# A change to a kernel

A Trainium2 kernel in Tile for eight cores. Each change is traced through the code before it is run; then its result is given, and at the end why.

## The inputs

From the reference program:

~~~python
D_MODEL = 1024
BATCH = 1
SEQ = 512
DEPTH = 2
F32 = jnp.float32
CTX_LEN = 256
GRID_W = 64
BRANCH_WIDTH = D_MODEL // 2
N_BRANCH = 3
POOL_GROUPS = 4
POOL_WINDOWS = (2, 4, 8, 16)
POOL_WIDTH = BRANCH_WIDTH
POOL_GDIM = POOL_WIDTH // POOL_GROUPS
M_HEADS = 4
M_HDIM = BRANCH_WIDTH // M_HEADS
M_WIDTH = M_HEADS * M_HDIM
M_CHUNK = 128
A_HDIM = 64
A_Q_HEADS = BRANCH_WIDTH // A_HDIM
A_KV_HEADS = A_Q_HEADS // 4
A_GROUP = A_Q_HEADS // A_KV_HEADS
A_Q_WIDTH = A_Q_HEADS * A_HDIM
A_KV_WIDTH = A_KV_HEADS * A_HDIM
WINDOW = 128
A_BLOCK = 128
ROPE_BASE = 10000.0
ROPE_PAIRS = A_HDIM // 4
D_FF = ((8 * D_MODEL + 3 * 256 - 1) // (3 * 256)) * 256
SPLIT_SIZES = (POOL_WIDTH, M_WIDTH, M_WIDTH, M_WIDTH, M_WIDTH, 2 * M_HEADS, 2 * M_HEADS,
               A_Q_WIDTH, A_KV_WIDTH, A_KV_WIDTH, N_BRANCH * D_MODEL)
IN_WIDTH = sum(SPLIT_SIZES)
DN_ALPHA = (2 * DEPTH) ** 0.25
DN_BETA = (8 * DEPTH) ** -0.25
LN_EPS = 1e-5
_drawn_inputs = setup_float32
def setup_float32(seed: int = 0) -> dict:
    key = jax.random.key(0)
    ks = jax.random.split(key, 24)
    L = DEPTH
    def nrm(k, shape, s):
        return jax.random.normal(k, shape, F32) * s
    return {
        'x': nrm(ks[0], (BATCH, SEQ, D_MODEL), 1.0),
        'c': nrm(ks[1], (BATCH, D_MODEL), 1.0),
        'ctx': nrm(ks[2], (BATCH, CTX_LEN, D_MODEL), 1.0),
        'c_ctx': nrm(ks[3], (D_MODEL,), 1.0),
        'w_mod': nrm(ks[4], (L, D_MODEL, 6 * D_MODEL), 0.5 * D_MODEL ** -0.5),
        'b_mod': nrm(ks[5], (L, 6 * D_MODEL), 0.01),
        'w_in': nrm(ks[6], (L, D_MODEL, IN_WIDTH), D_MODEL ** -0.5),
        'pool_w': nrm(ks[7], (L, POOL_GROUPS, POOL_GDIM, POOL_GDIM), POOL_GDIM ** -0.5),
        'pool_scale': 1.0 + nrm(ks[8], (L, POOL_WIDTH), 0.02),
        'm_b_i': nrm(ks[9], (L, 2, M_HEADS), 0.1),
        'm_b_f': jnp.linspace(3.0, 6.0, M_HEADS, dtype=F32) + nrm(ks[10], (L, 2, M_HEADS), 0.1),
        'm_norm_w': 1.0 + nrm(ks[11], (L, M_WIDTH), 0.02),
        'attn_sink': nrm(ks[12], (L, A_KV_HEADS, A_GROUP), 0.5),
        'w_branch': nrm(ks[13], (L, N_BRANCH, BRANCH_WIDTH, D_MODEL), BRANCH_WIDTH ** -0.5),
        'w_out': nrm(ks[14], (L, D_MODEL, D_MODEL), DN_BETA * D_MODEL ** -0.5),
        'ln1_g': 1.0 + nrm(ks[15], (L, D_MODEL), 0.02),
        'ln1_b': nrm(ks[16], (L, D_MODEL), 0.02),
        'ln2_g': 1.0 + nrm(ks[17], (L, D_MODEL), 0.02),
        'ln2_b': nrm(ks[18], (L, D_MODEL), 0.02),
        'w_ffn_gate': nrm(ks[19], (L, D_MODEL, D_FF), D_MODEL ** -0.5),
        'w_ffn_up': nrm(ks[20], (L, D_MODEL, D_FF), D_MODEL ** -0.5),
        'w_ffn_down': nrm(ks[21], (L, D_FF, D_MODEL), DN_BETA * D_FF ** -0.5),
    }
def setup_float32(seed=0):
    import zlib
    import numpy as np
    out = dict(_drawn_inputs(seed))
    spreads = {}
    factors = {'ctx': 3.78,
     'c_ctx': 3.193,
     'b_mod': 8.0,
     'pool_scale': 37.85,
     'm_b_i': 25.349,
     'm_norm_w': 60.675,
     'attn_sink': 64.0}
    for name, (base, spread) in spreads.items():
        noise = np.random.default_rng([zlib.crc32(name.encode()), seed]).standard_normal(out[name].shape)
        drawn = base * np.exp(spread * noise) if base else spread * noise
        out[name] = __import__('jax').numpy.asarray(drawn.astype(out[name].dtype))
    for name, factor in factors.items():
        out[name] = (out[name] * factor).astype(out[name].dtype)
    return out
def setup_inputs():
    return {k: jnp.asarray(v).astype(jnp.bfloat16) for k, v in setup_float32(0).items()}
~~~

## The kernel

This version passes the check below. Parts that the changes do not touch are left out, as marked.

~~~python
import numpy as np
import ml_dtypes
import concourse.bass as bass
from concourse import mybir
CORES = ("core_a", "core_b", "hbm")
F32 = mybir.dt.float32
BF = mybir.dt.bfloat16
A = mybir.AluOpType
AF = mybir.ActivationFunctionType
ALPHA = 4.0 ** 0.25
EPS = 1e-5
GROUP = [list(range(8))]
NEG = -1.0e30
def input_shard_spec():
    return {
        "x": (None, CORES, None),
        "ctx": (None, CORES, None),
        "w_branch": (None, None, None, CORES),
        "w_out": (None, None, CORES),
        "w_ffn_gate": (None, None, CORES),
        "w_ffn_up": (None, None, CORES),
        "w_ffn_down": (None, None, CORES),
    }
def _bf(a):
    return np.ascontiguousarray(np.asarray(a, dtype=np.float32).astype(ml_dtypes.bfloat16))
def _tables():
# ... lines 27 to 54 left out
    col = np.tile(np.arange(64), 8)
# ... lines 56 to 61 left out
    t["rope"] = _bf(np.concatenate([np.tile(cos, (2, 1)), np.tile(sin, (2, 1))], axis=1))
    bands = np.zeros((8, 128, 5 * 128))
    for r in range(8):
        w = (2, 4, 8, 16)[r // 2]
        T = 384
        P = np.zeros((T, T))
# ... lines 68 to 109 left out
def kernel(tc, ins, outs):
    nc = tc.nc
    V, S, PE, G, SP = nc.vector, nc.scalar, nc.tensor, nc.gpsimd, nc.sync
# ... lines 113 to 125 left out
    ):
        def ps(shape=(128, 512), dt=F32):
            return psA.tile(list(shape), dt, name="ps", tag="ps")
        def pf(shape=(128, 512), dt=F32):
            return psF.tile(list(shape), dt, name="pf", tag="pf")
        def p2b(shape=(128, 512), dt=F32):
            return psB.tile(list(shape), dt, name="p2b", tag="sp2")
        def slot(s, k):
            d = STR[s]
            g, c = divmod(k, d["nd"])
            h, c = divmod(c, d["nd"] // 2)
            return h * 4 + c * d["ng"] + g
        STR = {
# ... lines 139 to 141 left out
        c2 = sp_.tile([128, 8, 2], BF, name="c2")
        SP.dma_start(out=c2[:, :, 0], in_=ins["c"][0].rearrange("(p j) -> p j", p=128))
        SP.dma_start(out=c2[:, :, 1], in_=ins["c_ctx"].rearrange("(p j) -> p j", p=128))
        def load_mod(l, c0, nb, tags):
            ws = []
            jn = 8 // len(tags)
            src = ins["w_mod"][l].rearrange("(p j) c -> p j c", p=128)
            for i, tag in enumerate(tags):
                w = ap_.tile([128, jn, nb * 128], BF, name=f"wmod{l}_{c0}_{i}", tag=tag)
                ws.append(w)
            b = wp.tile([1, nb * 128], BF, name=f"bmod{l}_{c0}", tag="bm4" if nb == 4 else "bm")
            return ws, b, src, l, c0, nb
        def fetch_mod(t):
            ws, b, src, l, c0, nb = t
            jn = 8 // len(ws)
            for i, w in enumerate(ws):
                hold(w)
                SP.dma_start(out=w[:], in_=src[:, i * jn:(i + 1) * jn, bass.ds(pid * (nb * 128) + c0, nb * 128)])
            SP.dma_start(out=b[:], in_=ins["b_mod"][l:l + 1, bass.ds(pid * (nb * 128) + c0, nb * 128)])
        HOLD = [None]
        def hold(t):
            if HOLD[0] is not None:
                v = t[0:1]
                while len(v.shape) > 2:
                    v = v[:, 0]
                V.tensor_copy(v[:, 0:1], HOLD[0])
        xin = {}
        def load_x(s, nm, eng):
            d = STR[s]
            t = ap_.tile([128, d["F"]], BF, name=f"xin{s}", tag=f"xb{s}")
            for g in range(d["ng"]):
                eng.dma_start(out=t[g * d["tn"]:(g + 1) * d["tn"], :], in_=ins[nm][0][:, g * d["F"]:(g + 1) * d["F"]])
            xin[s] = t
        av = cp.tile([128, 256], F32, name="av")
        cbf = cp.tile([128, 576], BF, name="cbf")
        load_x("x", "x", S)
        S.dma_start(out=av[:], in_=tb["av"][:, :])
# ... lines 179 to 181 left out
        S.dma_start(out=cbf[:], in_=tb["cbf"][:, :])
        IDB, SWAP, MPREV, MNEXT, SEL = (cbf[:, 0:128], cbf[:, 128:256], cbf[:, 256:384], cbf[:, 384:512], cbf[:, 512:576])
        cf = cp.tile([128, 5 * 128 + 76], F32, name="cf")
        IDF, JF, TRIF, TRIB, ONES = (cf[:, i * 128:(i + 1) * 128] for i in range(5))
        I38, PM = cf[0:38, 640:678], cf[0:38, 678:716]
        STR["x"]["AV"], STR["c"]["AV"] = av[:, 0:128], av[:, 128:256]
        def win_parts(l):
            w = {}
            wr = ins["w_in"][l].rearrange("(k p) c -> p k c", p=128)
            h, kv = pid // 2, pid // 4
            def part(nm, pieces):
                t = wp.tile([128, 8, sum(n for _, n in pieces)], BF, name=f"{nm}_{l}", tag=nm)
                o = 0
                hold(t)
                for off, n in pieces:
                    SP.dma_start(out=t[:, :, o:o + n], in_=wr[:, :, off if isinstance(off, slice) else bass.ds(off, n)])
                    o += n
                w[nm] = t
            def first():
                part("wA", [(pid * 64, 64), (kv * 64 + 3216, 64), (h * 128 + 1536, 128), (slice(2560, 2576), 16)])
                b16 = wp.tile([128, 16], BF, name=f"b16{l}")
                SP.dma_start(out=b16[:, 0:8], in_=ins["m_b_i"][l].flatten().unsqueeze(0).to_broadcast([128, 8]))
                SP.dma_start(out=b16[:, 8:16], in_=ins["m_b_f"][l].flatten().unsqueeze(0).to_broadcast([128, 8]))
                w["b16"] = b16
                nsk = wp.tile([1, 1], BF, name=f"nsk{l}")
                SP.dma_start(out=nsk[:], in_=ins["attn_sink"][l].flatten().unsqueeze(0)[:, bass.ds(pid, 1)])
                w["sink"] = nsk
                part("wQK", [(pid * 64 + 2576, 64), (kv * 64 + 3088, 64)])
            def second():
                part("wK", [(h * 128 + 1024, 128)])
                part("wQO", [(h * 128 + 512, 128), (h * 128 + 2048, 128)])
            def third():
                part("wG", [(pid * 128 + 3344 + i * 1024, 128) for i in range(3)])
            return w, first, second, third
        T_ = {}
        def load_tables(names):
# ... lines 218 to 223 left out
            ):
                if nm not in names:
                    continue
                T_[nm] = cp.tile(shape, dt, name=nm)
                hold(T_[nm])
                SP.dma_start(out=T_[nm][:], in_=src)
        def load_mid(l, w):
            wb = ins["w_branch"][l]
            def ld(nm, shape, src, rows=slice(0, 128)):
                t = wp.tile(shape, BF, name=f"{nm}_{l}", tag=nm)
                hold(t[rows])
                SP.dma_start(out=t[rows], in_=src)
                w[nm] = t
            ld("pw", [128, 4, 128], ins["pool_w"][l].rearrange("g c d -> c g d"))
            sc4 = wp.tile([128, 8], BF, name=f"sc4_{l}", tag="sc4")
            hold(sc4)
            SP.dma_start(out=sc4[:, 0:4], in_=ins["pool_scale"][l].rearrange("(g p) -> p g", p=128))
            SP.dma_start(out=sc4[:, 4:8], in_=ins["m_norm_w"][l].rearrange("(g p) -> p g", p=128))
            w["sc4"] = sc4
            ld("w0r", [128, 4, 128], wb[0].rearrange("(h p) c -> p h c", p=128))
            ld("w1", [128, 4, 128], wb[1].rearrange("(h p) c -> p h c", p=128))
            ld("w2", [128, 8, 128], wb[2].rearrange("(h p) c -> p h c", p=64), slice(64, 128))
            ld("wo", [128, 8, 128], ins["w_out"][l].rearrange("(h p) c -> p h c", p=128))
        def load_ln(l, w):
            for nm in ("ln1_g", "ln1_b", "ln2_g", "ln2_b"):
                for s in ("x", "c") if l == 0 else ("x",):
                    d = STR[s]
                    t = wp.tile([128, d["F"]], BF, name=f"{nm}{s}_{l}", tag=nm + s)
                    hold(t)
                    for g in range(d["ng"]):
                        SP.dma_start(out=t[g * d["tn"]:(g + 1) * d["tn"], :], in_=ins[nm][l:l + 1, g * d["F"]:(g + 1) * d["F"]].to_broadcast([d["tn"], d["F"]]))
                    w[nm + s] = t
        def prep_mid(l, w, after):
            sc4f = wp.tile([128, 8], F32, name=f"sc4f_{l}", tag="sc4f")
            V.tensor_copy(sc4f[0:1, 0:1], after)
            V.tensor_copy(sc4f[:], w["sc4"][:])
            w1s = wp.tile([128, 4, 128], BF, name=f"w1s_{l}", tag="w1s")
            w0s = wp.tile([128, 4, 128], BF, name=f"w0s_{l}", tag="w0s")
            for g in range(4):
                V.tensor_scalar(w1s[:, g, :], w["w1"][:, g, :], sc4f[:, 4 + g:5 + g], 0.5, A.mult, A.mult)
                V.tensor_scalar(w0s[:, g, :], w["w0r"][:, g, :], sc4f[:, g:g + 1], None, A.mult)
            pT = pf((128, 512), BF)
            for g in range(4):
                PE.transpose(pT[:, g * 128:(g + 1) * 128], w["pw"][:, g, :], IDB)
            pwT = wp.tile([128, 512], BF, name=f"pwT_{l}", tag="pwT")
            S.copy(pwT[:], pT[:, 0:512])
            w0p = wp.tile([64, 8, 128], BF, name=f"w0p_{l}", tag="w0p")
            for hf in range(2):
                q = pf((64, 512))
                for r in range(4):
                    rr = hf * 4 + r
                    PE.matmul(q[:, r * 128:(r + 1) * 128], lhsT=pwT[:, rr * 64:(rr + 1) * 64], rhs=w0s[:, rr // 2, :], start=True, stop=True)
                S.copy(w0p[:, hf * 4:hf * 4 + 4, :], q[:].rearrange("p (r c) -> p r c", r=4))
            w["w0p"], w["w1s"] = w0p, w1s
        def load_ffn(l, w):
            g = wp.tile([128, 8, 352], BF, name=f"wg_{l}", tag="wg")
            u = wp.tile([128, 8, 352], BF, name=f"wu_{l}", tag="wu")
            d = wp.tile([128, 8, 3, 128], BF, name=f"wd_{l}", tag="wd")
            for t in (g, u, d):
                hold(t)
            SP.dma_start(out=g[:], in_=ins["w_ffn_gate"][l].rearrange("(k p) c -> p k c", p=128))
            SP.dma_start(out=u[:], in_=ins["w_ffn_up"][l].rearrange("(k p) c -> p k c", p=128))
            src = ins["w_ffn_down"][l].rearrange("(r f) c -> f r c", r=8)
            for b in range(3):
                n = 128 if b < 2 else 96
                SP.dma_start(out=d[0:n, :, b, :], in_=src[b * 128:b * 128 + n, :, :])
            w["g"], w["u"], w["d"] = g, u, d
        apad = cp.tile([128, 2, 38], F32, name="apad")
        G.memset(apad[:], 0.0)
        zz12 = cp.tile([128, 6], F32, name="zz12")
        G.memset(zz12[:], 0.0)
        zz = cp.tile([38, 128], F32, name="zz")
        G.memset(zz[:], 0.0)
        negM = cp.tile([38, 128], F32, name="negM")
        G.memset(negM[:], 0.0)
        mhalf = cp.tile([128, 1], F32, name="mhalf")
        G.memset(mhalf[:], -0.5)
        ones2 = cp.tile([1, 128], BF, name="ones2")
        G.memset(ones2[:], 1.0)
        pvv = cp.tile([128, 6, 257], BF, name="pvv")
        G.memset(pvv[:, :, 256:257], 1.0)
        dum = cp.tile([1, 16], BF, name="dum")
# ... lines 306 to 309 left out
        c2t = sp_.tile([128, 16], F32, name="c2t")
        S.activation(c2t[:], c2[:].rearrange("p j t -> p (j t)"), AF.Tanh, scale=0.5)
        c2s = cp.tile([128, 8, 2], BF, name="c2s")
        c2u = sp_.tile([128, 16], F32, name="c2u")
        V.scalar_tensor_tensor(c2u[:], c2t[:], 1.0, c2[:].rearrange("p j t -> p (j t)"), A.add, A.mult)
        V.tensor_scalar(c2s[:].rearrange("p j t -> p (j t)"), c2u[:], 0.5, None, A.mult)
        def exchange(o, i, pat, kind="repeat"):
            with tc.collective(replica_groups=GROUP, shared_outs=[o], sems=1) as cc:
                (recv,) = cc.sems
                inc = cc.remote_dma_broadcast_einops(o, i, remote_sem=recv, **{kind: pat})
                cc.wait_inc(recv, inc, acquire=[o])
        def modulation(l, wb, nb, nm):
            ws, bmod = wb[0], wb[1]
            jn = 8 // len(ws)
            p = pf((128, 2 * nb))
            for b in range(nb):
                for j in range(8):
                    PE.matmul(p[:, b * 2:b * 2 + 2], lhsT=ws[j // jn][:, j % jn, b * 128:(b + 1) * 128], rhs=c2s[:, j, :], start=j == 0, stop=False)
                PE.matmul(p[:, b * 2:b * 2 + 2], lhsT=bmod[:, b * 128:(b + 1) * 128], rhs=ones2[:, 0:2], start=False, stop=True)
            mine = cp.tile([128, 2 * nb], F32, name=f"modmine{nm}")
            V.tensor_copy(mine[:], p[:, 0:2 * nb])
            ma = cp.tile([128, 8, 2 * nb], F32, name=f"modall{nm}")
            exchange(ma[:], mine[:], "R p f -> S p R f")
            return ma[:].rearrange("p r (b t) -> p (r b) t", b=nb)
        def mod_scale(mv):
            V.tensor_scalar(mv, mv, 1.0, None, A.add)
            return mv
        def mod_gate(l, nm, view, base):
            g = cp.tile([128, 2], F32, name=f"{nm}_{l}")
            V.tensor_scalar(g[:], view[:, bass.ds(vpid + base, 1), :].rearrange("p o t -> p (o t)"), 0.5, None, A.mult)
            return g
        def pow_rstd(r):
            G.tensor_tensor(r, r, mhalf[0:r.shape[0], :], A.pow)
        def stats(src, d):
            bs = sp_.tile([128, 6], F32, name="lnbs")
            V.bn_stats(bs[:], src)
            mv = sp_.tile([128, 2], F32, name="lnmv")
            V.bn_aggr(mv[:], bs[:])
            V.scalar_tensor_tensor(mv[:, 1:2], mv[:, 0:1], mv[:, 0:1], mv[:, 1:2], A.mult, A.add)
            p = ps((128, 2))
            PE.matmul(p[:, 0:2], lhsT=d["AV"], rhs=mv[:], start=True, stop=True)
            s2 = sp_.tile([128, 2], F32, name="lns2")
            V.tensor_copy(s2[:], p[:, 0:2])
            r = sp_.tile([128, 1], F32, name="lnr")
            V.scalar_tensor_tensor(r[:], s2[:, 0:1], s2[:, 0:1], s2[:, 1:2], A.mult, A.subtract)
            V.tensor_scalar(r[:], r[:], -1.0, EPS, A.mult, A.add)
            pow_rstd(r[:])
            return s2[:, 0:1], r[:]
        def ln_norm(s, src):
            d = STR[s]
            mu, r = stats(src[:], d)
            xn = ap_.tile([128, d["F"]], BF, name="xn", tag=f"xb{s}")
            V.tensor_scalar(xn[:], src[:], mu, r, A.subtract, A.mult)
            nh = d["nd"] // 2
            pT = []
            for h in range(2):
                p = ps((128, 256), BF)
                for c in range(nh):
                    PE.transpose(p[:, c * 128:(c + 1) * 128], xn[:, (h * nh + c) * 128:(h * nh + c + 1) * 128], IDB)
                pT.append(p)
            return pT
        def modulate(s, pT, sc, sh):
            d = STR[s]
            tn, nh, nd = d["tn"], d["nd"] // 2, d["nd"]
            mine = []
            for h in range(2):
                m = ap_.tile([128, 4, tn], BF, name="hmine", tag=f"hm{h}{s}")
                for c in range(nh):
                    for g in range(d["ng"]):
                        k = g * nd + h * nh + c
                        src = pT[h][:, c * 128 + g * tn:c * 128 + (g + 1) * tn]
                        a, b = sc[:, k, d["ti"]:d["ti"] + 1], sh[:, k, d["ti"]:d["ti"] + 1]
                        if h == 0:
                            V.tensor_scalar(m[:, c * d["ng"] + g, :], src, a, b, A.mult, A.add)
                        else:
                            S.activation(m[:, c * d["ng"] + g, :], src, AF.Identity, scale=a, bias=b)
                mine.append(m)
            return mine
        def gather_h(mines, name):
            outs_, ins_, res = [], [], {}
            for s, mine in mines.items():
                d = STR[s]
                hT = ap_.tile([128, 8, d["T"]], BF, name=f"h{s}{name}", tag=f"h{s}")
                res[s] = hT
                ov = hT[:].rearrange("p (h k) (r t) -> p h k r t", h=2, r=8)
                for h in range(2):
                    outs_.append(ov[:, h])
                    ins_.append(mine[h][:])
            with tc.collective(replica_groups=GROUP, shared_outs=outs_, sems=1) as cc:
                (recv,) = cc.sems
                inc = 0
                for o_, i_ in zip(outs_, ins_):
                    inc += cc.remote_dma_broadcast_einops(o_, i_, remote_sem=recv, repeat="R p k t -> S p k R t")
                cc.wait_inc(recv, inc, acquire=outs_)
            return res
        def mod_gather(s, pT, sc, sh, name):
            return gather_h({s: modulate(s, pT, sc, sh)}, name)[s]
        WP0, WP1 = win_parts(0), win_parts(1)
        W = [WP0[0], WP1[0]]
        WP0[1]()
        mA = modulation(0, wmA, 2, "0a")
        sc1 = mod_scale(mA[:, 8:16, :])
        xres = {}
        hT = {}
        pT0 = {}
        for s in ("x", "c"):
            xres[s] = ap_.tile([128, STR[s]["F"]], F32, name="xres", tag=f"xres{s}", bufs=2)
            V.tensor_copy(xres[s][:], xin[s][:])
            pT0[s] = ln_norm(s, xres[s])
        hT = gather_h({s: modulate(s, pT0[s], sc1, mA[:, 0:8, :]) for s in ("x", "c")}, "a")
        HOLD[0] = hT["c"][0:1, 0, 0:1]
        hold(cf)
        SP.dma_start(out=cf[:], in_=tb["cf"][:, :])
# ... lines 423 to 431 left out
        for l in range(2):
            last = l == 1
            w = W[l]
            streams = ("x",) if last else ("x", "c")
            NQ = 256 if last else 384
            nslot = 2 if last else 3
            def xr(k):
                return hT["x"][:, slot("x", k), :]
            def cr(k):
                return hT["c"][:, slot("c", k), :]
            def proj(wt, c0, rhs_fn, n, alloc=ps):
                p = alloc((128, 512))
                for k in range(8):
                    PE.matmul(p[:, 0:n], lhsT=wt[:, k, c0:c0 + 128], rhs=rhs_fn(k), start=k == 0, stop=k == 7)
                return p
            tg = ap_.tile([128, 3, 768], F32, name="tg", tag="tg")
            oT = ap_.tile([128, 384], F32, name="oT")
            def gate_fill(i, s):
                def go():
                    o, n = STR[s]["o"], STR[s]["T"]
                    p = proj(w["wG"], i * 128, xr if s == "x" else cr, n, pf)
                    S.activation(tg[:, i, o:o + n], p[:, 0:n], AF.Tanh, scale=0.5)
                return go
            def qx(k):
                return hT["x"][:, slot("x", k), bass.ds(ppar * 256, 256)]
            def qc(k):
                return hT["c"][:, slot("c", k), bass.ds(ppar * 128, 128)]
            def q_proj(c0, alloc=ps):
                p = alloc((128, 512))
                for k in range(8):
                    PE.matmul(p[:, 0:256], lhsT=w["wQO"][:, k, c0:c0 + 128], rhs=qx(k), start=k == 0, stop=k == 7)
                if not last:
                    for k in range(8):
                        PE.matmul(p[:, 256:384], lhsT=w["wQO"][:, k, c0:c0 + 128], rhs=qc(k), start=k == 0, stop=k == 7)
                return p
            def o_fill():
                p = q_proj(128, pf)
                S.activation(oT[:, 0:NQ], p[:, 0:NQ], AF.Tanh, scale=0.5)
            gt = ap_.tile([128, 12, 8], F32, name="gt")
            b16v = w["b16"][:].rearrange("p (t d h) -> p d t h", t=2, d=2)
            for b in range(6):
                p = ps((128, 512))
                for k in range(8):
                    lt = hT["x"][:, slot("x", k), b * 128:(b + 1) * 128] if b < 4 else hT["c"][:, slot("c", k), (b - 4) * 128:(b - 3) * 128]
                    PE.matmul(p[:, 0:272], lhsT=lt, rhs=w["wA"][:, k, :], start=k == 0, stop=k == 7)
                S.copy(pvv[:, b, 0:256], p[:, 0:256])
# ... lines 478 to 481 left out
                V.tensor_tensor(
                    gt[:, f:bb + 1:bb - f, :].rearrange("p d (t h) -> p d t h", t=2),
                    p[:, 256:272].rearrange("p (t d h) -> p d t h", t=2, d=2),
                    b16v, A.add)
            gs = sp_.tile([128, 12, 2], F32, name="gs")
            V.tensor_copy(gs[:], gt[:].rearrange("p s (t h) -> p s t h", t=2)[:, :, :, bass.ds(vpid // 2, 1)].rearrange("p s t o -> p s (t o)"))
            ab = sp_.tile([128, 12], F32, name="ab")
            V.scalar_tensor_tensor(ab[:], gs[:, :, 1], -1.0, gs[:, :, 1], A.mult, A.min)
            ex = sp_.tile([128, 12], F32, name="ex")
            S.activation(ex[:], ab[:], AF.Exp)
            lg = sp_.tile([128, 12], F32, name="lg")
            S.activation(lg[:], ex[:], AF.Ln, bias=1.0)
            S.activation(dum[:, 1:2], lg[0:1, 0:1], AF.Exp)
            lf = sp_.tile([128, 12], F32, name="lf")
            V.scalar_tensor_tensor(lf[:], gs[:, :, 1], 0.0, lg[:], A.min, A.subtract)
            bp = p2b((128, 12))
            bpv = bp[:, 0:12].rearrange("p (d s) -> p d s", d=2)
            PE.matmul(bp[:, 0:12], lhsT=ONES, rhs=apad[:, 0, 8:20], start=True, stop=False, skip_group_check=True)
            lfp = sp_.tile([128, 2, 6], F32, name="lfp")
            for d in range(2):
                V.tensor_tensor_scan(lfp[:, d, :], lf[:, d * 6:d * 6 + 6], zz12[:, 0:6], 0.0, A.add, A.add)
            PE.matmul(bp[:, 0:6], lhsT=TRIF, rhs=lf[:, 0:6], start=False, stop=False, skip_group_check=True)
            PE.matmul(bp[:, 6:12], lhsT=TRIB, rhs=lf[:, 6:12], start=False, stop=False, skip_group_check=True)
            PE.matmul(bpv[:, :, 1:6], lhsT=ONES, rhs=lfp[:, :, 0:5], start=False, stop=True, skip_group_check=True)
            Bc = sp_.tile([128, 12], F32, name="Bc")
            V.tensor_copy(Bc[:], bp[:, 0:12])
            V.tensor_tensor(apad[:, 0, 0:6], gs[:, 0:6, 0], Bc[:, 0:6], A.subtract)
            V.tensor_tensor(apad[:, 1, 32:38], gs[:, 6:12, 0], Bc[:, 6:12], A.subtract)
            rp = p2b((38, 128))
            PE.matmul(rp[:], lhsT=apad[:, 0, :], rhs=IDF, start=True, stop=False)
            PE.matmul(rp[:], lhsT=apad[:, 1, :], rhs=JF, start=False, stop=True)
            msc = sp_.tile([38, 128], F32, name="msc")
            V.tensor_tensor_scan(msc[:], rp[:], zz[:], 0.0, A.max, A.max)
            dg = sp_.tile([38, 38], F32, name="dg")
            V.tensor_scalar(dg[:], I38, msc[:, 127:128], None, A.mult)
            pp = p2b((38, 38))
            PE.matmul(pp[:], lhsT=ONES[0:38, 0:38], rhs=dg[:], start=True, stop=True)
            pmx = sp_.tile([38, 38], F32, name="pmx")
            V.tensor_tensor(pmx[:], pp[:], PM, A.mult)
            pre = sp_.tile([38, 1], F32, name="pre")
# ... lines 522 to 524 left out
            XD = ap_.tile([128, 2, 384], F32, name="XD", tag="XD")
            xp = p2b((128, 2, 512))
            for d in range(2):
                for s in range(nslot):
                    PE.matmul(xp[:, d, s * 128:(s + 1) * 128], lhsT=T_["selb"][:, (d * 3 + s) * 128:(d * 3 + s + 1) * 128], rhs=negM[:], start=True, stop=True)
            V.tensor_copy(XD[:, :, 0:nslot * 128], xp[:, :, 0:nslot * 128])
            qk = ap_.tile([128, 512], BF, name="qk", tag="qk")
            qkr = ap_.tile([128, 768], BF, name="qkr", tag="qkr")
# ... lines 533 to 538 left out
            r12 = ap_.tile([128, 2, 512], F32, name="r12", tag="rr")
# ... lines 540 to 543 left out
            kT = ap_.tile([128, 768], BF, name="kT", tag="kT")
# ... lines 545 to 547 left out
            qT = ap_.tile([128, 384], BF, name="qT")
# ... lines 549 to 551 left out
            kk = ap_.tile([64, 768], BF, name="kk")
# ... lines 553 to 556 left out
            snk8 = sp_.tile([1, 1], BF, name="snk8")
            V.tensor_scalar(snk8[:], w["sink"][:], 8.0, None, A.mult)
            def em_rows():
                mcp = ps((128, 38))
                PE.matmul(mcp[:], lhsT=negM[:], rhs=I38, start=True, stop=True)
                em = sp_.tile([128, 12], F32, name="em")
                V.tensor_tensor(em[:, 0:6], mcp[:, 0:6], Bc[:, 0:6], A.subtract)
                V.tensor_tensor(em[:, 6:12], mcp[:, 32:38], Bc[:, 6:12], A.subtract)
                emo = sp_.tile([128, 6, 12], F32, name="emo")
                V.tensor_tensor(emo[:], em[:].unsqueeze(1).to_broadcast([128, 6, 12]), T_["oneh"][:].rearrange("p (a b) -> p a b", a=6), A.mult)
                em6s = sp_.tile([128, 6], F32, name="em6s")
                V.reduce_sum(em6s[:], emo[:], axis=mybir.AxisListType.X)
                em6 = sp_.tile([128, 6], F32, name="em6")
                S.activation(em6[:], em6s[:], AF.Exp)
                return em6
            ubA = ap_.tile([128, 768], BF, name="ubA", tag="ubA")
            ubM = ap_.tile([128, 384], BF, name="ubM", tag="ubM")
            def pool_fill(o, nb, tb0):
                def go():
                    p = pf((64, 512))
                    bands = T_["bands"]
                    for j in range(nb):
                        srcs = [(j, 0 if j == 0 else (2 if j == nb - 1 else 1))]
                        if j > 0:
                            srcs.append((j - 1, 3))
                        if j < nb - 1:
                            srcs.append((j + 1, 4))
                        for i, (sb, bi) in enumerate(srcs):
                            PE.matmul(p[:, j * 128:(j + 1) * 128], lhsT=pvv[:, tb0 + sb, 0:64], rhs=bands[:, bi * 128:(bi + 1) * 128], start=i == 0, stop=i == len(srcs) - 1)
                    S.copy(ubA[0:64, o:o + nb * 128], p[:, 0:nb * 128])
# ... lines 587 to 589 left out
            def a1(i):
                o, j, isx = ablk[i]
                sp2 = psB.tile([128, 641], F32, name="sp2")
# ... lines 593 to 606 left out
                mx = sp_.tile([128, 1], F32, name="mx")
                V.reduce_max(mx[:], sp2[:, 0:n + 1], axis=mybir.AxisListType.X)
                nm = sp_.tile([128, 1], F32, name="nm")
                V.tensor_scalar(nm[:], mx[:], -0.125, None, A.mult)
                P = sp_.tile([128, 641], BF, name="P")
                rs = sp_.tile([128, 1], F32, name="rs", bufs=4)
# ... lines 613 to 615 left out
            def a2(i):
                P, kbs, n, rs = st_[i]
                tp = ps((128, 640), BF)
                for c in range(n // 128):
                    PE.transpose(tp[:, c * 128:(c + 1) * 128], P[:, c * 128:(c + 1) * 128], IDB)
                PT = sp_.tile([128, 640], BF, name="PT")
                S.copy(PT[:, 0:n], tp[:, 0:n])
                st_[i].append(PT)
            def a3(i):
                P, kbs, n, rs, PT = st_[i]
                avp = ps((128, 64))
                for c in range(n // 128):
                    PE.matmul(avp[:, 0:64], lhsT=PT[:, c * 128:(c + 1) * 128], rhs=pvv[:, kbs[c], 64:128], start=c == 0, stop=c == n // 128 - 1)
                osb = sp_.tile([128, 64], BF, name="osb")
                V.tensor_scalar(osb[:], avp[:, 0:64], rs[:], None, A.mult)
                st_[i].append(osb)
            def a4(i):
                o, j, isx = ablk[i]
                osb = st_[i][-1]
                op = ps((128, 128))
                PE.matmul(op[64:128, :], lhsT=osb[:], rhs=IDB, start=True, stop=True)
                V.tensor_copy(ubA[64:128, o + j * 128:o + (j + 1) * 128], op[64:128, :])
            PX = ap_.tile([128, 6, 2, 384], BF, name="PX", tag="PX")
            SC_ = float(128 ** -0.5)
# ... lines 640 to 642 left out
            def m1(b, eng):
# ... lines 644 to 648 left out
                else:
                    tm = sp_.tile([128, 2, 384], F32, name="tm", tag="tm")
                    eng.tensor_tensor(tm[:, :, 0:wq], XD[:, :, 0:wq], mkv[:, :, offm[b]:offm[b] + wq], A.add)
                E = sp_.tile([128, 2, 384], BF, name="E", tag="E")
# ... lines 653 to 659 left out
            R_ = {}
            def ro1():
                hp = psB.tile([128, 2, 512], F32, name="hp", tag="sp2")
# ... lines 663 to 669 left out
                nq = sp_.tile([128, 6], F32, name="nq")
                nq3 = nq[:, 0:2 * nslot].rearrange("p (b j) -> p b j", b=2)
                V.tensor_copy(nq3, hp[:, :, 128:129 + (nslot - 1) * 129:129])
                dn = sp_.tile([128, 6], F32, name="dn")
# ... lines 674 to 678 left out
                hf3 = sp_.tile([128, 3, 128], F32, name="hf3", tag="tm")
                hs3 = sp_.tile([128, 3, 128], F32, name="hs3", tag="tm")
                mvs = sp_.tile([128, 3, 2], F32, name="hmv")
# ... lines 682 to 684 left out
                for sl in range(nslot):
                    j = sl * 2 + 1
                    V.scalar_tensor_tensor(hs3[:, sl, :], hp[:, j // nslot, (j % nslot) * 129:(j % nslot) * 129 + 128], dn[:, j:j + 1], hf3[:, sl, :], A.mult, A.add)
                    st = sp_.tile([128, 6], F32, name="hst")
# ... lines 689 to 691 left out
            def ro2():
                hs3, mvs = R_["v"]
                rst = sp_.tile([128, 3], F32, name="hrst")
                V.tensor_scalar(rst[:, 0:nslot], mvs[:, 0:nslot, 1], EPS, None, A.add)
                G.tensor_tensor(rst[:, 0:nslot], rst[:, 0:nslot], mhalf[:].to_broadcast([128, nslot]), A.pow)
                tpo = ps((128, 384), BF)
                for sl in range(nslot):
                    hn = sp_.tile([128, 128], BF, name="hn", bufs=3)
                    V.tensor_scalar(hn[:], hs3[:, sl, :], mvs[:, sl, 0:1], rst[:, sl:sl + 1], A.subtract, A.mult)
                    PE.transpose(tpo[:, sl * 128:(sl + 1) * 128], hn[:], IDB)
                V.scalar_tensor_tensor(ubM[:, 0:NQ], oT[:, 0:NQ], 1.0, tpo[:, 0:NQ], A.add, A.mult)
            UA = ap_.tile([128, 8, 768], BF, name="UA", tag="bigA")
            UM = ap_.tile([128, 8, 384], BF, name="UM", tag="UM")
            FX = [gate_fill(i, "x") for i in range(3)]
            FC = [] if last else [gate_fill(i, "c") for i in range(3)]
# ... lines 707 to 756 left out
            if l == 0:
                HOLD[0] = None
                for f in WP1[1:3]:
                    f()
            else:
                mB = mod1[:, 16:48, :]
            g1 = mod_gate(l, "g1", mB, 0)
            g2 = mod_gate(l, "g2", mB, 24)
            sc2 = mod_scale(mB[:, 16:24, :])
            sh2 = mB[:, 8:16, :]
            Y = {}
            for s in streams:
                o, n = STR[s]["o"], STR[s]["T"]
                pb = []
                p, p2 = ps(), p2b()
                for r in range(8):
                    PE.matmul(p[:, 0:n], lhsT=w["w0p"][:, r, :], rhs=UA[0:64, r, o:o + n], start=r == 0, stop=r == 7)
                    PE.matmul(p2[:, 0:n], lhsT=w["w2"][64:128, r, :], rhs=UA[64:128, r, o:o + n], start=r == 0, stop=r == 7)
                pb += [p, p2]
                p = pf()
                for h in range(4):
                    mo = 0 if s == "x" else 256
                    PE.matmul(p[:, 0:n], lhsT=w["w1s"][:, h, :], rhs=UM[:, 2 * h:2 * h + 2, mo:mo + n // 2], start=h == 0, stop=h == 3)
                pb.append(p)
                y01 = ap_.tile([128, 2, 512], F32, name="y01", tag="rr")
                y2 = ap_.tile([128, 512], F32, name="y2", tag="XD")
                y3 = sp_.tile([128, 512], F32, name="y3", tag="tm")
                for i, gi in enumerate((0, 2, 1)):
                    yo = y01[:, i, 0:n] if i < 2 else y2[:, 0:n]
                    V.scalar_tensor_tensor(yo, tg[:, gi, o:o + n], 1.0, pb[i][:, 0:n], A.add, A.mult)
                    if i == 1:
                        V.tensor_tensor(y3[:, 0:n], y01[:, 0, 0:n], y01[:, 1, 0:n], A.add)
                yb = ap_.tile([128, n], BF, name="yb", tag=f"xb{s}")
                V.tensor_tensor(yb[:], y3[:, 0:n], y2[:, 0:n], A.add)
                Yt = ap_.tile([128, 8, n], BF, name="Y", tag="bigB" if s == "x" else "UM")
                exchange(Yt[:], yb[:], "R p f -> S p R f")
                Y[s] = Yt
            def send(s, sb):
                d = STR[s]
                rc = ap_.tile([128, 8, d["tn"]], BF, name="rc", tag=f"rc{s}")
                exchange(rc[:], sb[:], "R p S t -> S p R t", "rearrange")
                return rc
            def col_out(s, steps, o, n, sb, gcol):
                p = ps()
                tn, gi = STR[s]["tn"], STR[s]["ti"]
                for i, (a, b) in enumerate(steps):
                    PE.matmul(p[:, 0:n], lhsT=a, rhs=b, start=i == 0, stop=i == len(steps) - 1)
                V.tensor_scalar(sb[:, o // tn:(o + n) // tn, :], p[:, 0:n].rearrange("p (s t) -> p s t", t=tn), gcol[:, gi:gi + 1], None, A.mult)
            def post_norm(s, rc, xprev, gn, bn, out_dt):
                d = STR[s]
                tn, F = d["tn"], d["F"]
                p = ps()
                for k in range(8):
                    g, c = divmod(k, d["nd"])
                    PE.matmul(p[g * tn:(g + 1) * tn, c * 128:(c + 1) * 128], lhsT=rc[:, k, :], rhs=IDB, start=True, stop=True)
                rt = ap_.tile([128, 2, F], F32, name="r", tag="rr" if s == "x" else "rrc")
                r, t = rt[:, 0, :], rt[:, 1, :]
                V.scalar_tensor_tensor(r, xprev[:], ALPHA, p[:, 0:F], A.mult, A.add)
                mu, rs = stats(r, d)
                V.scalar_tensor_tensor(t, r, mu, gn[:], A.subtract, A.mult)
                if out_dt == F32:
                    xo = ap_.tile([128, F], F32, name="xres", tag=f"xres{s}", bufs=2)
                else:
                    xo = ap_.tile([128, F], BF, name="xo", tag="xb" + s)
                V.scalar_tensor_tensor(xo[:], t, rs, bn[:], A.mult, A.add)
                return xo
            rc, x1, h2 = {}, {}, {}
            for s in streams:
                d = STR[s]
                sb = ap_.tile([128, 8, d["tn"]], BF, name="sb", tag=f"sb{s}")
                col_out(s, [(w["wo"][:, r, :], Y[s][:, r, :]) for r in range(8)], 0, d["T"], sb, g1)
                rc[s] = send(s, sb)
            for s in streams:
                x1[s] = post_norm(s, rc[s], xres[s], w["ln1_g" + s], w["ln1_b" + s], F32)
                h2[s] = mod_gather(s, ln_norm(s, x1[s]), sc2, sh2, "b")
            if l == 0:
                wm1 = load_mod(1, 0, 6, ["UM", "PX"])
                HOLD[0] = h2["c"][0:1, 0, 0:1]
                fetch_mod(wm1)
                WP1[3]()
            chunks = [("x", 0), ("x", 256)] + ([] if last else [("c", 0)])
            HXs = []
            for ci, (s, o) in enumerate(chunks):
                hsrc = h2[s]
                n = 256
                hid = ap_.tile([128, 3, n], BF, name=f"hid{ci}", tag=("qkr", "XD", "kT")[ci])
                for b in range(3):
                    cs = 128 if b < 2 else 96
                    pg, pu = ps(), p2b()
                    for k in range(8):
                        PE.matmul(pg[0:cs, 0:n], lhsT=w["g"][:, k, b * 128:b * 128 + cs], rhs=hsrc[:, slot(s, k), o:o + n], start=k == 0, stop=k == 7)
                    for k in range(8):
                        PE.matmul(pu[0:cs, 0:n], lhsT=w["u"][:, k, b * 128:b * 128 + cs], rhs=hsrc[:, slot(s, k), o:o + n], start=k == 0, stop=k == 7)
                    th = sp_.tile([128, 512], F32, name="th", tag="tm")
                    S.activation(th[0:cs, 0:n], pg[0:cs, 0:n], AF.Tanh, scale=0.5)
                    s1 = sp_.tile([128, 256], F32, name="s1", tag="E")
                    V.scalar_tensor_tensor(s1[0:cs, 0:n], th[0:cs, 0:n], 1.0, pg[0:cs, 0:n], A.add, A.mult)
                    V.tensor_tensor(hid[0:cs, b, :], s1[0:cs, 0:n], pu[0:cs, 0:n], A.mult)
                HX = ap_.tile([128, 8, 3, n], BF, name=f"HX{ci}", tag=("bigA", "bigB", "bigC")[ci])
                outs_ = [HX[:, :, 0:2, :], HX[0:96, :, 2, :]]
                with tc.collective(replica_groups=GROUP, shared_outs=outs_, sems=1) as cc:
                    (recv,) = cc.sems
                    inc = cc.remote_dma_broadcast_einops(outs_[0], hid[:, 0:2, :], remote_sem=recv, repeat="R p b t -> S p R b t")
                    inc += cc.remote_dma_broadcast_einops(outs_[1], hid[0:96, 2, :], remote_sem=recv, repeat="R p t -> S p R t")
                    cc.wait_inc(recv, inc, acquire=outs_)
                HXs.append(HX)
            if l == 0:
                mod1 = modulation(1, wm1, 6, "1")
            sb = {s: ap_.tile([128, 8, STR[s]["tn"]], BF, name="sb", tag=f"sb{s}") for s in streams}
            for ci, (s, o) in enumerate(chunks):
                steps = [(w["d"][0:(128 if b < 2 else 96), r, b, :], HXs[ci][0:(128 if b < 2 else 96), r, b, :]) for r in range(8) for b in range(3)]
                col_out(s, steps, o, 256, sb[s], g2)
                if ci >= 1:
                    rc[s] = send(s, sb[s])
            xo = {}
            for s in streams:
                xo[s] = post_norm(s, rc[s], x1[s], w["ln2_g" + s], w["ln2_b" + s], BF if last else F32)
                if not last:
                    if s == "x":
                        sc1 = mod_scale(mod1[:, 8:16, :])
                    hT[s] = mod_gather(s, ln_norm(s, xo[s]), sc1, mod1[:, 0:8, :], "a")
            xres = xo
            if not last:
                HOLD[0] = hT["c"][0:1, 0, 0:1]
                load_ffn(1, W[1])
                load_mid(1, W[1])
                load_ln(1, W[1])
            else:
                og = ap_.tile([128, 8, 512], BF, name="og", tag="bigA")
                exchange(og[:], xo["x"][:], "R p f -> S p R f")
                for hf in range(2):
                    (SP if hf else S).dma_start(out=outs[0][0].rearrange("(r p) f -> p r f", r=8)[:, :, hf * 512:(hf + 1) * 512], in_=og[hf * 64:(hf + 1) * 64, :, :])
~~~

## The check

Each version is built for the chip and then run in the instruction-level simulator with its race detector on. The run must end, and the outputs must be finite and agree with the reference within bounds. A version can fail by a data race, a semaphore race, a deadlock, NaN or inf, wrong values, a read of memory that it has not written, or a refusal by the build. The simulator fills memory that was never written with NaN and refuses most reads of bytes that still belong to an earlier tile. Tile gives a tile its slot at its first write; tiles of one tag take their slots in the order in which the code first writes them, while other ready work may be reordered; a deadlock over slots is found when the kernel is built.

## Change 1, to the kernel above

~~~diff
--- before.py
+++ after.py
@@ -298,6 +298,10 @@
         G.memset(negM[:], 0.0)
         mhalf = cp.tile([128, 1], F32, name="mhalf")
         G.memset(mhalf[:], -0.5)
+        epsr = cp.tile([1, 128], F32, name="epsr")
+        G.memset(epsr[:], EPS)
+        onef = cp.tile([1, 1], F32, name="onef")
+        G.memset(onef[:], 1.0)
         ones2 = cp.tile([1, 128], BF, name="ones2")
         G.memset(ones2[:], 1.0)
         pvv = cp.tile([128, 6, 257], BF, name="pvv")
@@ -340,26 +344,48 @@
             return g
         def pow_rstd(r):
             G.tensor_tensor(r, r, mhalf[0:r.shape[0], :], A.pow)
+        def run(*gens):
+            res = [None] * len(gens)
+            live = list(enumerate(gens))
+            while live:
+                for it in list(live):
+                    try:
+                        next(it[1])
+                    except StopIteration as e:
+                        res[it[0]] = e.value
+                        live.remove(it)
+            return res
+        def warm(lhs, n):
+            p = pf()
+            for _ in range(n):
+                PE.matmul(p[:], lhsT=lhs, rhs=cbf[:, 0:512], start=True, stop=True)
         def stats(src, d):
             bs = sp_.tile([128, 6], F32, name="lnbs")
             V.bn_stats(bs[:], src)
-            mv = sp_.tile([128, 2], F32, name="lnmv")
-            V.bn_aggr(mv[:], bs[:])
+            yield
+            mv = sp_.tile([128, 3], F32, name="lnmv", bufs=4)
+            V.bn_aggr(mv[:, 0:2], bs[:])
+            yield
             V.scalar_tensor_tensor(mv[:, 1:2], mv[:, 0:1], mv[:, 0:1], mv[:, 1:2], A.mult, A.add)
-            p = ps((128, 2))
-            PE.matmul(p[:, 0:2], lhsT=d["AV"], rhs=mv[:], start=True, stop=True)
-            s2 = sp_.tile([128, 2], F32, name="lns2")
-            V.tensor_copy(s2[:], p[:, 0:2])
-            r = sp_.tile([128, 1], F32, name="lnr")
-            V.scalar_tensor_tensor(r[:], s2[:, 0:1], s2[:, 0:1], s2[:, 1:2], A.mult, A.subtract)
-            V.tensor_scalar(r[:], r[:], -1.0, EPS, A.mult, A.add)
+            V.tensor_scalar(mv[:, 2:3], mv[:, 0:1], -1.0, None, A.mult)
+            yield
+            p = ps((128, 3))
+            PE.matmul(p[:, 0:3], lhsT=d["AV"], rhs=mv[:], start=True, stop=False, skip_group_check=True)
+            PE.matmul(p[:, 1:2], lhsT=epsr[:], rhs=onef[:], start=False, stop=True, skip_group_check=True)
+            s2 = sp_.tile([128, 1], F32, name="lns2", bufs=4)
+            r = sp_.tile([128, 1], F32, name="lnr", bufs=4)
+            V.tensor_copy(s2[:], p[:, 2:3])
+            V.scalar_tensor_tensor(r[:], p[:, 0:1], s2[:], p[:, 1:2], A.mult, A.add)
+            yield
             pow_rstd(r[:])
-            return s2[:, 0:1], r[:]
+            yield
+            return s2[:], r[:]
         def ln_norm(s, src):
             d = STR[s]
-            mu, r = stats(src[:], d)
+            mu, r = yield from stats(src[:], d)
             xn = ap_.tile([128, d["F"]], BF, name="xn", tag=f"xb{s}")
-            V.tensor_scalar(xn[:], src[:], mu, r, A.subtract, A.mult)
+            V.tensor_scalar(xn[:], src[:], mu, r, A.add, A.mult)
+            yield
             nh = d["nd"] // 2
             pT = []
             for h in range(2):
@@ -367,7 +393,8 @@
                 for c in range(nh):
                     PE.transpose(p[:, c * 128:(c + 1) * 128], xn[:, (h * nh + c) * 128:(h * nh + c + 1) * 128], IDB)
                 pT.append(p)
-            return pT
+            yield
+            return pT, xn
         def modulate(s, pT, sc, sh):
             d = STR[s]
             tn, nh, nd = d["tn"], d["nd"] // 2, d["nd"]
@@ -386,37 +413,35 @@
                 mine.append(m)
             return mine
         def gather_h(mines, name):
-            outs_, ins_, res = [], [], {}
+            outs_, ins_, res = {}, {}, {}
             for s, mine in mines.items():
                 d = STR[s]
                 hT = ap_.tile([128, 8, d["T"]], BF, name=f"h{s}{name}", tag=f"h{s}")
                 res[s] = hT
                 ov = hT[:].rearrange("p (h k) (r t) -> p h k r t", h=2, r=8)
-                for h in range(2):
-                    outs_.append(ov[:, h])
-                    ins_.append(mine[h][:])
-            with tc.collective(replica_groups=GROUP, shared_outs=outs_, sems=1) as cc:
-                (recv,) = cc.sems
-                inc = 0
-                for o_, i_ in zip(outs_, ins_):
-                    inc += cc.remote_dma_broadcast_einops(o_, i_, remote_sem=recv, repeat="R p k t -> S p k R t")
-                cc.wait_inc(recv, inc, acquire=outs_)
+                outs_[s] = [ov[:, h] for h in range(2)]
+                ins_[s] = [mine[h][:] for h in range(2)]
+            with tc.collective(replica_groups=GROUP, shared_outs=sum(outs_.values(), []), sems=len(mines)) as cc:
+                incs = []
+                for recv, s in zip(cc.sems, mines):
+                    incs.append(sum(cc.remote_dma_broadcast_einops(o_, i_, remote_sem=recv, repeat="R p k t -> S p k R t") for o_, i_ in zip(outs_[s], ins_[s])))
+                for recv, s, inc in zip(cc.sems, mines, incs):
+                    cc.wait_inc(recv, inc, acquire=outs_[s])
             return res
-        def mod_gather(s, pT, sc, sh, name):
-            return gather_h({s: modulate(s, pT, sc, sh)}, name)[s]
         WP0, WP1 = win_parts(0), win_parts(1)
         W = [WP0[0], WP1[0]]
         WP0[1]()
         mA = modulation(0, wmA, 2, "0a")
         sc1 = mod_scale(mA[:, 8:16, :])
         xres = {}
-        hT = {}
-        pT0 = {}
-        for s in ("x", "c"):
+        def first_ln(s):
             xres[s] = ap_.tile([128, STR[s]["F"]], F32, name="xres", tag=f"xres{s}", bufs=2)
             V.tensor_copy(xres[s][:], xin[s][:])
-            pT0[s] = ln_norm(s, xres[s])
-        hT = gather_h({s: modulate(s, pT0[s], sc1, mA[:, 0:8, :]) for s in ("x", "c")}, "a")
+            yield
+            return (yield from ln_norm(s, xres[s]))
+        pT0 = dict(zip(("x", "c"), run(*(first_ln(s) for s in ("x", "c")))))
+        warm(pT0["c"][1][:, 0:128], 14)
+        hT = gather_h({s: modulate(s, pT0[s][0], sc1, mA[:, 0:8, :]) for s in ("x", "c")}, "a")
         HOLD[0] = hT["c"][0:1, 0, 0:1]
         hold(cf)
         SP.dma_start(out=cf[:], in_=tb["cf"][:, :])
@@ -494,6 +519,8 @@
             S.activation(dum[:, 1:2], lg[0:1, 0:1], AF.Exp)
             lf = sp_.tile([128, 12], F32, name="lf")
             V.scalar_tensor_tensor(lf[:], gs[:, :, 1], 0.0, lg[:], A.min, A.subtract)
+            pin = pf((12, 2))
+            PE.matmul(pin[:, 0:1], lhsT=gs[:, :, 1], rhs=zz12[:, 0:1], start=True, stop=True)
             bp = p2b((128, 12))
             bpv = bp[:, 0:12].rearrange("p (d s) -> p d s", d=2)
             PE.matmul(bp[:, 0:12], lhsT=ONES, rhs=apad[:, 0, 8:20], start=True, stop=False, skip_group_check=True)
@@ -791,11 +818,15 @@
                 Yt = ap_.tile([128, 8, n], BF, name="Y", tag="bigB" if s == "x" else "UM")
                 exchange(Yt[:], yb[:], "R p f -> S p R f")
                 Y[s] = Yt
-            def send(s, sb):
-                d = STR[s]
-                rc = ap_.tile([128, 8, d["tn"]], BF, name="rc", tag=f"rc{s}")
-                exchange(rc[:], sb[:], "R p S t -> S p R t", "rearrange")
-                return rc
+            def send(sbs):
+                rcs = {}
+                for s in sbs:
+                    rcs[s] = ap_.tile([128, 8, STR[s]["tn"]], BF, name="rc", tag=f"rc{s}")
+                with tc.collective(replica_groups=GROUP, shared_outs=[t[:] for t in rcs.values()], sems=len(sbs)) as cc:
+                    incs = [cc.remote_dma_broadcast_einops(rcs[s][:], sbs[s][:], remote_sem=recv, rearrange="R p S t -> S p R t") for recv, s in zip(cc.sems, sbs)]
+                    for recv, s, inc in zip(cc.sems, sbs, incs):
+                        cc.wait_inc(recv, inc, acquire=[rcs[s][:]])
+                return rcs
             def col_out(s, steps, o, n, sb, gcol):
                 p = ps()
                 tn, gi = STR[s]["tn"], STR[s]["ti"]
@@ -812,23 +843,30 @@
                 rt = ap_.tile([128, 2, F], F32, name="r", tag="rr" if s == "x" else "rrc")
                 r, t = rt[:, 0, :], rt[:, 1, :]
                 V.scalar_tensor_tensor(r, xprev[:], ALPHA, p[:, 0:F], A.mult, A.add)
-                mu, rs = stats(r, d)
-                V.scalar_tensor_tensor(t, r, mu, gn[:], A.subtract, A.mult)
+                yield
+                mu, rs = yield from stats(r, d)
+                V.scalar_tensor_tensor(t, r, mu, gn[:], A.add, A.mult)
+                yield
                 if out_dt == F32:
                     xo = ap_.tile([128, F], F32, name="xres", tag=f"xres{s}", bufs=2)
                 else:
                     xo = ap_.tile([128, F], BF, name="xo", tag="xb" + s)
                 V.scalar_tensor_tensor(xo[:], t, rs, bn[:], A.mult, A.add)
+                yield
                 return xo
-            rc, x1, h2 = {}, {}, {}
+            def next_h(s, rcs, xprev, gn, bn, dst):
+                dst[s] = yield from post_norm(s, rcs[s], xprev[s], gn, bn, F32)
+                return (yield from ln_norm(s, dst[s]))
+            warm(yb[:, 0:128], 6)
+            sbs, x1 = {}, {}
             for s in streams:
                 d = STR[s]
-                sb = ap_.tile([128, 8, d["tn"]], BF, name="sb", tag=f"sb{s}")
-                col_out(s, [(w["wo"][:, r, :], Y[s][:, r, :]) for r in range(8)], 0, d["T"], sb, g1)
-                rc[s] = send(s, sb)
-            for s in streams:
-                x1[s] = post_norm(s, rc[s], xres[s], w["ln1_g" + s], w["ln1_b" + s], F32)
-                h2[s] = mod_gather(s, ln_norm(s, x1[s]), sc2, sh2, "b")
+                sbs[s] = ap_.tile([128, 8, d["tn"]], BF, name="sb", tag=f"sb{s}")
+                col_out(s, [(w["wo"][:, r, :], Y[s][:, r, :]) for r in range(8)], 0, d["T"], sbs[s], g1)
+            rc = send(sbs)
+            pTs = dict(zip(streams, run(*(next_h(s, rc, xres, w["ln1_g" + s], w["ln1_b" + s], x1) for s in streams))))
+            warm(pTs[streams[-1]][1][:, 0:128], 12)
+            h2 = gather_h({s: modulate(s, pTs[s][0], sc2, sh2) for s in streams}, "b")
             if l == 0:
                 wm1 = load_mod(1, 0, 6, ["UM", "PX"])
                 HOLD[0] = h2["c"][0:1, 0, 0:1]
@@ -866,23 +904,21 @@
             for ci, (s, o) in enumerate(chunks):
                 steps = [(w["d"][0:(128 if b < 2 else 96), r, b, :], HXs[ci][0:(128 if b < 2 else 96), r, b, :]) for r in range(8) for b in range(3)]
                 col_out(s, steps, o, 256, sb[s], g2)
-                if ci >= 1:
-                    rc[s] = send(s, sb[s])
-            xo = {}
-            for s in streams:
-                xo[s] = post_norm(s, rc[s], x1[s], w["ln2_g" + s], w["ln2_b" + s], BF if last else F32)
-                if not last:
-                    if s == "x":
-                        sc1 = mod_scale(mod1[:, 8:16, :])
-                    hT[s] = mod_gather(s, ln_norm(s, xo[s]), sc1, mod1[:, 0:8, :], "a")
-            xres = xo
+            rc = send(sb)
             if not last:
+                sc1 = mod_scale(mod1[:, 8:16, :])
+                xo = {}
+                pTs = dict(zip(streams, run(*(next_h(s, rc, x1, w["ln2_g" + s], w["ln2_b" + s], xo) for s in streams))))
+                warm(pTs["c"][1][:, 0:128], 12)
+                hT = gather_h({s: modulate(s, pTs[s][0], sc1, mod1[:, 0:8, :]) for s in streams}, "a")
+                xres = xo
                 HOLD[0] = hT["c"][0:1, 0, 0:1]
                 load_ffn(1, W[1])
                 load_mid(1, W[1])
                 load_ln(1, W[1])
             else:
                 og = ap_.tile([128, 8, 512], BF, name="og", tag="bigA")
-                exchange(og[:], xo["x"][:], "R p f -> S p R f")
+                (xl,) = run(post_norm("x", rc["x"], x1["x"], w["ln2_gx"], w["ln2_bx"], BF))
+                exchange(og[:], xl[:], "R p f -> S p R f")
                 for hf in range(2):
                     (SP if hf else S).dma_start(out=outs[0][0].rearrange("(r p) f -> p r f", r=8)[:, :, hf * 512:(hf + 1) * 512], in_=og[hf * 64:(hf + 1) * 64, :, :])
~~~

### Trace

1. The hunks in order.
 - Constants: `epsr` [1,128] and `onef` [1,1], both F32 in `cp`, are set by GpSimd.
 - `run` steps generators in turn. `warm` issues bf16 matmuls into a `pf` tile.
 - `stats` becomes a generator. `lnmv` has 3 columns and bufs=4, a second matmul adds EPS, and the shift is returned as minus the mean.
 - `ln_norm` becomes a generator, uses `A.add`, and returns `pT, xn`.
 - `gather_h` uses one semaphore per stream. `mod_gather` is gone.
 - The first LN runs x and c interleaved, followed by `warm(...,14)`.
 - `pin` is a [12,2] `pf` tile with one fp32 matmul.
 - `send` takes a dict and has one semaphore per stream.
 - `post_norm` becomes a generator and `next_h` is a new one, with warms of 6 and 12 and joint gathers.
 - The tail uses one `send(sb)`, and the final norm goes through `run`.

2. Do the statistics keep their value? `bn_aggr(mv[:, 0:2])` gives mean m and variance v. Column 1 becomes m·m+v, and column 2 becomes -m. All three columns are written before `rhs=mv[:]` is read. The AV matmul gives p0=mu, p1=E[x²], p2=-mu. `epsr` is K=1, M=128 and `onef` is K=1, N=1, so the second matmul yields EPS on every partition of column 1. `r = p0*s2 + p1` is -mu²+E[x²]+EPS, the old quantity. The sign flip must reach every user: `xn` uses `A.add` and `post_norm` uses `A.add`. Those are the two printed callers, so the algebra holds.

3. Does the EPS matmul add or overwrite? The first matmul has `start=True` over columns 0:3 and sets their written-bits in all four quadrants. The second has `start=False` at 1:2, so it accumulates there, as the Trainium skill states on its PSUM page for a matmul without the first flag. TensorE matmuls complete in program order. Columns 0 and 2 are complete after the first matmul, and the tile is read only after both by Tile's dependencies. Closed by `start=False, stop=True` on a column whose bit is set.

4. Are the operands of the new vector line legal? `V.scalar_tensor_tensor(r[:], p[:, 0:1], s2[:], p[:, 1:2], A.mult, A.add)` has in0 and in1 both in PSUM; `s2` is an SBUF pointer scalar. The old line took all three from SBUF. The Trainium skill's PSUM page says that VectorE may take at most one tensor input from PSUM, and that the chip reads the second as zeros with no error. On silicon the result would be r = -mu² and a NaN from `A.pow`. The first norm of stream x would meet it. The rule describes the chip's datapath; the page names no refusal, and the printed lines do not show whether the simulator copies the zero read. If the simulator reads both operands, r is positive, at least about EPS. This stays open and is the largest risk.

5. Does `run` return values in place? With two generators `live` holds (0,gx),(1,gc), and each round steps both. Both have the same number of yields. On `StopIteration`, `res[0]` or `res[1]` takes `e.value`, and iteration is over `list(live)`, so removal skips nobody. `zip(("x","c"), ...)` restores the names. In layer 1 `streams` is one entry; `(xl,) = run(...)` unpacks a one-element list. Correct.

6. Can the interleaving deadlock over slots? `ps` first writes in the first LN run p_x, p_c, then two transposes for x and two for c. The statistics tiles free after `r`. Before the change, the two x transposes were also traced ahead of c's two and of their readers, so the peak of four live in code order is unchanged. The x `modulate` reads need nothing from c's transposes, so a late c slot is released by work that does not wait on it. In `next_h` the `post_norm` tiles die at `r`, before the statistics tiles. `lnmv`, `lns2` and `lnr` have four slots for two streams. `lnbs` frees at `bn_aggr`, which does not wait for the other stream. The pool depths are left out, but no cycle appears in the dependencies.

7. Does `warm` read or spoil anything? `cbf[:, 0:512]` lies within 576 columns and is loaded by `S.dma_start`. The c `xn` is [128,256] and `[:, 0:128]` was written by `V.tensor_scalar`. `yb` is c's in layer 0 and x's in layer 1, complete before its exchange. The output is one 2 KiB bank, [128,512] F32, never read. Every matmul has `start=True`; repeated writes are on one engine. The next `xb` tile must wait for the release that these reads join.

8. Is `pin` well shaped? The stationary operand `gs[:, :, 1]` is [128,12] with step 2, and the moving operand `zz12[:, 0:1]` is [128,1]; the output is `pin[:, 0:1]` with 12 partitions. `gs` is fully written by its copy and `zz12` by memset. The unwritten column 1 is never read.

9. Semaphores of the joint collectives. In `gather_h`, x and c each get their own `recv`. Stream x sums two broadcasts into its own `inc` and waits on it; so does c. Neither stream's increment can meet the other's wait. `send` pairs `cc.sems`, `sbs` and `incs` in one dict order; with one stream `sems` is 1. `acquire` names each stream's own outputs, and `shared_outs` lists all of them. All cores issue the same sequence.

10. What did the removed sends order? Formerly `if ci >= 1` sent x after chunk 1 and c after chunk 2. Now `send(sb)` follows all the chunks, so all eight destination groups of each `sb` are written: chunk 0 fills 0:4 and chunk 1 fills 4:8 for x with tn=64, and c fills 0:8 with tn=32. Tile orders these writes before the send.

11. Lifetimes and names. `xres` has two buffers: the old residual and x1, then xo takes the old slot, whose reader was the first `post_norm`. `sc1` now precedes the norms but touches only `mod1[:, 8:16]`, scaled once; layer 1 takes 16:48. `hT["c"]` exists when HOLD is set in layer 0. No printed use of `mod_gather` remains. `og` takes its bigA slot only at the exchange, after HX0's reads. The left-out lines 707 to 756 are not guessed at.

12. Weighing. The algebra, accumulation, slots, semaphores and sign changes all close. The riskiest new access is the pair `p[:, 0:1]`, `p[:, 1:2]` in one VectorE instruction, which no printed line closes; should it be modelled or refused, the first norm fails with NaN or at the build. Everything else is consistent, and the simulator is not stated to copy the chip's zero read. A narrow pass is forecast, with that line as the likely point of failure.

Verdict before the run: it passes the check (chance of passing: 56 in 100).

### Result

The version was refused by the build.

~~~text
ValueError: I-233: both tensor inputs of this Vector instruction are in PSUM, and the engine takes the second as zeros. Copy one of them to SBUF first
I-233 was traced at kernel.py:443
~~~

## Why change 1 failed

Another version passed the same check. Against the failing version:

~~~diff
--- before.py
+++ after.py
@@ -372,14 +372,14 @@
             p = ps((128, 3))
             PE.matmul(p[:, 0:3], lhsT=d["AV"], rhs=mv[:], start=True, stop=False, skip_group_check=True)
             PE.matmul(p[:, 1:2], lhsT=epsr[:], rhs=onef[:], start=False, stop=True, skip_group_check=True)
-            s2 = sp_.tile([128, 1], F32, name="lns2", bufs=4)
+            s2 = sp_.tile([128, 3], F32, name="lns2", bufs=4)
             r = sp_.tile([128, 1], F32, name="lnr", bufs=4)
-            V.tensor_copy(s2[:], p[:, 2:3])
-            V.scalar_tensor_tensor(r[:], p[:, 0:1], s2[:], p[:, 1:2], A.mult, A.add)
+            V.tensor_copy(s2[:], p[:, 0:3])
+            V.scalar_tensor_tensor(r[:], s2[:, 0:1], s2[:, 2:3], s2[:, 1:2], A.mult, A.add)
             yield
             pow_rstd(r[:])
             yield
-            return s2[:], r[:]
+            return s2[:, 2:3], r[:]
         def ln_norm(s, src):
             d = STR[s]
             mu, r = yield from stats(src[:], d)
~~~

The build refuses this line in `stats`:

`V.scalar_tensor_tensor(r[:], p[:, 0:1], s2[:], p[:, 1:2], A.mult, A.add)`

Its two tensor inputs are `p[:, 0:1]` and `p[:, 1:2]`. Both lie in `p = ps((128, 3))`, the tile that the two matmuls above it write, so both are in PSUM. `s2[:]` is the per-partition scalar and does not count as a tensor input. The message states the deciding rule: a Vector instruction may not take both tensor inputs from PSUM, because the engine takes the second as zeros. The Trainium skill's PSUM page gives the same limit of one. That the build enforces it comes from the message. The message names I-233 without printing its text; within the change, this is the Vector instruction that fits.

Before the change, `s2` held both statistics after `V.tensor_copy(s2[:], p[:, 0:2])`, and the old line read only `s2`. The change narrowed `s2` to one column, for the negated mean, and sent the other two reads straight to PSUM.

The repair widens `s2` to three columns, copies `p[:, 0:3]`, and reads every operand from SBUF. The returned shift becomes `s2[:, 2:3]`, the same value. This cures the fault: the offending operands are gone and the arithmetic is unchanged.

On a chip. The build refuses this version, so no program exists and nothing reaches a chip.

The trace in hindsight. Step 4 found the place and the rule, quoted the exact line, then left it open: "the page names no refusal, and the printed lines do not show whether the simulator copies the zero read." Step 12 then forecast a narrow pass on that gap. The check's own description lists "a refusal by the build" among the failures, and the rule stood on the PSUM page, so an operand pair that breaks it should have decided the verdict.

Step 4 also predicted r = -mu² if the second input reads as zeros. The line computes `p[:, 0:1]` times `s2[:]` plus that input, and zero for it does give -mu², so that arithmetic stands.

Step 6 gives a peak of four `ps` tiles live in code order. The printed code supports the four transposes live in code order, two per stream. The depth of the pool is not printed, so the step's conclusion rests on its dependency argument. The repaired version, which keeps this order, passed.

To carry over. When a change drops or narrows a copy from PSUM to SBUF, recheck each Vector instruction that used it: at most one tensor input may remain in PSUM, and a pointer scalar does not count. A broken operand rule is itself the finding.
